# A change to a kernel

A Trainium2 kernel in raw Bass. Each change is traced through the code before it is run; then its result is given, and at the end why.

## The inputs

From the reference program:

~~~python
D_MODEL = 1024
BATCH = 1
SEQ = 512
DEPTH = 1
N_MIXERS = 2
N_HYENA_LAYERS = (DEPTH + N_MIXERS - 1) // N_MIXERS
N_NA_LAYERS = DEPTH // N_MIXERS
GRID_W = 64
RMS_EPS = 1e-6
HY_SHORT_CONV = 3
HY_EMB_DIM = 33
HY_N_BANDS = (HY_EMB_DIM - 1) // 2
HY_FILTER_WIDTH = 64
HY_FAST_DECAY_PCT = 0.3
HY_SLOW_DECAY_PCT = 1.5
HY_DECAY_TARGET = 1e-2
NA_HEADS = 16
NA_HEAD_DIM = D_MODEL // NA_HEADS
NA_KH = 8
NA_KW = 16
FFN_HIDDEN = -(-8 * D_MODEL // (3 * 256)) * 256
DEPTH_2 = 2
CHUNK = 64
N_MEM = 256
A_GROUPS = 4
A_GROUP_DIM = 128
A_WIDTH = A_GROUPS * A_GROUP_DIM
A_BLOCK = 128
FOX_HEADS = 8
FOX_HEAD_DIM = 64
FOX_WIDTH = FOX_HEADS * FOX_HEAD_DIM
Q_BLOCK = 128
POOL_WINDOWS = (2, 4, 8, 16)
POOL_GROUP_DIM = 128
POOL_WIDTH = len(POOL_WINDOWS) * POOL_GROUP_DIM
CONV_WIDTH = 512
CONV_K = 3
MIX_WIDTH = 1024
EVEN_IN = 2 * A_WIDTH + 3 * FOX_WIDTH + FOX_HEADS
ODD_IN = POOL_WIDTH + 3 * CONV_WIDTH
XA_HEADS = 4
XA_HEAD_DIM = 128
XA_WIDTH = XA_HEADS * XA_HEAD_DIM
def setup_inputs(seed=0):
    out = dict(first_inputs(seed))
    for name, value in second_inputs(seed + 1).items():
        if name != "x":
            out[name + "_2"] = value
    return out
def setup_inputs(seed=0):
    import zlib
    import numpy as np
    out = dict(_drawn_inputs(seed))
    spreads = {}
    factors = {'norm_ffn': 2.74,
     'hy_f_b1': 8.0,
     'hy_f_b2': 8.0,
     'hy_f_b3': 8.0,
     'hy_f_freq': 8.0,
     'g_xa_2': 8.0,
     'g_mem_2': 5.503,
     'xa_gq_2': 8.0,
     'xa_gk_2': 8.0,
     'e_g_qn_2': 6.017,
     'e_g_kn_2': 5.236,
     'o_s_pool_2': 2.932}
    for name, (base, spread) in spreads.items():
        noise = np.random.default_rng([zlib.crc32(name.encode()), seed]).standard_normal(out[name].shape)
        drawn = base * np.exp(spread * noise) if base else spread * noise
        out[name] = __import__('jax').numpy.asarray(drawn.astype(out[name].dtype))
    for name, factor in factors.items():
        out[name] = (out[name] * factor).astype(out[name].dtype)
    return out
~~~

## The kernel

This version passes the check below. Parts that the changes do not touch are left out, as marked.

~~~python
import math
from contextlib import ExitStack, contextmanager
import numpy as np
import concourse.bass as bass
from concourse import mybir
P = 128
T = 512
D = 1024
KT = D // P
TT = T // P
FF = -(-(8 * D) // (3 * 256)) * 256
FT = FF // P
# ... lines 13 to 19 left out
XH, XD = 4, 128
# ... lines 21 to 40 left out
COL, NCOL = param_columns()
# ... lines 42 to 87 left out
    order = [("S", 0, j) for j in range(tiles)]
# ... lines 89 to 95 left out
TAPS_AFTER = {2: (0, 0), 3: (0, 1), 4: (0, 2), 5: (0, 3), 7: (1, 0), 8: (1, 1), 9: (1, 2), 10: (1, 3)}
# ... lines 97 to 108 left out
class Count:
    def __init__(self, sem, step=1):
        self.sem, self.step, self.n, self.i, self.per = sem, step, 0, None, 0
# ... lines 112 to 114 left out
    def next(self, k=1):
        self.n += k
        return self.value()
@contextmanager
def counted_loop(eng, trips, counts):
    start = {c: c.n for c in counts}
    with eng.Fori(0, trips) as i:
        for c, per in counts.items():
            c.i, c.per = i, per
        yield i
    for c, per in counts.items():
        assert c.n - start[c] == per, (c.sem, c.n - start[c], per)
        c.i, c.n = None, c.n + per * (trips - 1)
def build(nc, ins, out):
# ... lines 129 to 145 left out
    param = at("param", [P, NCOL])
    ca = at("const_a_sb", [P, NCA])
    small = at("small", [P, 136])
# ... lines 149 to 156 left out
    a_hi = at("a_hi", [P, KT, T], F32R)
    a_lo = at("a_lo", [P, KT, T], F32R)
    tmp = [at(f"tmp{i}", [P, T]) for i in range(5)]
    rstd = at("rstd", [P, T])
    sumsq_at = base[0]
    sumsq = at("sumsq", [P, T])
    sq_at = base[0]
    sq = at("sq", [P, T])
# ... lines 165 to 169 left out
    def par(name, k=0, rows=P):
        return param[0:rows, COL[name] + k:COL[name] + k + 1]
# ... lines 172 to 248 left out
    late, _ = area(u_at)
# ... lines 250 to 283 left out
    acc = ctx.enter_context(nc.psum_tensor("acc", [P, 4, 512], F32))
    aux = ctx.enter_context(nc.psum_tensor("aux", [P, 4, 512], F32))
    def sem(name):
        return ctx.enter_context(nc.semaphore(name))
# ... lines 288 to 293 left out
    acc_free = sem("acc_free")
# ... lines 295 to 349 left out
    def _(pe):
        lo_seen, acc_freed, aux_freed = Count(w_lo_ready), Count(acc_free), Count(aux_free)
        inputs, squares = Count(pe_input), Count(sq_ready)
        n_acc, n_aux, scores = [0], [0], [0]
        def block_done(outs):
            block_outs.append(outs + scores[0] if outs else 0)
            if outs:
                scores[0] = 0
        def open_acc(name=None):
            acc_mark[name] = n_acc[0]
            if n_acc[0] >= 4:
                pe.wait_ge(acc_free, acc_freed.next())
            n_acc[0] += 1
            return acc[:, (n_acc[0] - 1) % 4, :]
        def open_aux(name=None):
            if n_aux[0] >= 4:
                pe.wait_ge(aux_free, aux_freed.next())
# ... lines 367 to 371 left out
        def operand(k=1):
            pe.wait_ge(pe_input, inputs.next(k))
        def second_half():
            pe.wait_ge(w_lo_ready, lo_seen.next())
        def block_in(k, width, whole=False):
            pe.wait_ge(w_lo_ready, lo_seen.next(2 if whole else 1))
            s = len(block_outs) % 2
            return [w[s][:, 0:k * width].rearrange("p (k c) -> p k c", k=k) for w in (w_hi, w_lo)]
        def exact(o, l_hi, l_lo, r_hi, r_lo, start, stop):
            nc.tensor.matmul(o, l_hi, r_hi, start=start, stop=False)
            nc.tensor.matmul(o, l_hi, r_lo, start=False, stop=False)
# ... lines 383 to 395 stand in the diff
                    last = exact(bank[0:rows, 0:n], wh[:, k, cs], wl[:, k, cs], r_hi[:, k, 0:n], r_lo[:, k, 0:n],
                                 k == 0, k == kt - 1)
                last.then_inc(acc_ready, 1)
                if between and o == 0:
                    between()
            block_done(outs)
        def token_blocks(l_hi, l_lo, tiles, name=None, between=None):
            banks = []
            for b in range(2):
                wh, wl = block_in(4, 512)
                for t in range(tiles):
                    if b == 0:
                        banks.append(open_acc((name, t)))
                    for k in range(4):
                        if t == 0 and k == 2:
                            second_half()
                        ts = slice(t * P, (t + 1) * P)
# ... lines 413 to 416 left out
                if b == 0:
                    last.then_inc(w_passed, 1)
                block_done(tiles if b else 0)
                if between and b == 0:
# ... lines 421 to 427 stand in the diff
            bank = open_aux("stats_columns")
            for j, s in enumerate(sums):
                for t in range(TT):
                    last = nc.tensor.matmul(bank[:, TT * j + t:TT * j + t + 1], s[:, t * P:(t + 1) * P], ones[:, 0:1],
# ... lines 432 to 439 left out
        def plain(name, l, r, rows=P, n=T):
            bank = open_aux(name)
            nc.tensor.matmul(bank[0:rows, 0:n], l, r, start=True, stop=True).then_inc(aux_ready, 1)
        def out_projection(r_hi, r_lo, ready=0, after_first=None):
            for j in range(4):
                wide_block(r_hi, r_lo, wait_from=ready if j == 0 else KT)
# ... lines 446 to 452 left out
        def layer(j):
            if j:
                pe.wait_ge(sine_ready, j)
            plain(("layer", j), (fw1, fw2, fw3)[j][:, :], (hbuf if j else feat)[:, :], rows=64)
        pe.wait_ge(in_ident, 16)
        pe.wait_ge(in_gain, 16)
        transposes("gain", [row_a[0:8, :]])
        for k in range(KT):
# ... lines 461 to 474 left out
        def x_stats():
            aux_result(("x", KT - 1))
            stats(wait=False)
        for b in range(12):
            between = {0: x_stats, 1: lambda: layer(1), 2: lambda: layer(2)}.get(b)
            if b - 1 in TAPS_AFTER:
                between = lambda b=b: taps(*TAPS_AFTER[b - 1])
            wide_block(a_hi, a_lo, between=between, wait_from=0 if b == 0 else KT)
# ... lines 483 to 507 left out
        def tap_norms():
            pe.wait_ge(tap_sum, 2 * TT)
            for h, sums in enumerate((sumsq, sq)):
# ... lines 511 to 515 left out
        def inverse(half):
            wh, wl = block_in(4, T, whole=True)
            banks = [open_acc() for _ in range(4)]
            for j in range(2):
                operand()
                for ct in range(4):
                    cs = slice(ct * P, (ct + 1) * P)
                    for odd in range(2):
                        ns = slice(256 * odd, 256 * (odd + 1))
# ... lines 525 to 532 left out
                elif j == 0:
                    pe.wait_ge(in_x_again, 16)
                    for k in range(KT):
                        transposes(("x again", k), [x_again[:, t, k * P:(k + 1) * P] for t in range(TT)])
            block_done(4)
        signal(0)
        forward(0)
        inverse(0)
        forward(1)
        operand(4)
# ... lines 543 to 549 stand in the diff
                    wide_block(a_hi, a_lo)
            block_outs.extend([2, 2] * (FT // 2 - 2))
            n_acc[0] += 4 * (FT // 2 - 2)
            h_in = [0]
            for pair in range(4):
                banks = []
                for k0, k1 in DOWN:
                    wh, wl = block_in(k1 - k0, 256)
                    for o in range(2):
                        if k0 == 0:
                            banks.append(open_acc())
                        cs = slice(o * P, (o + 1) * P)
                        for k in range(k0, k1):
                            if h_in[0] == k:
                                operand()
                                h_in[0] += 1
                            if o == 0 and k - k0 == 4:
                                second_half()
                            last = exact(banks[o], wh[:, k - k0, cs], wl[:, k - k0, cs], h_hi[:, k, :], h_lo[:, k, :],
                                         k == 0, k == FT - 1)
                        if k1 == FT:
                            last.then_inc(acc_ready, 1)
                    if k1 != FT:
                        last.then_inc(w_passed, 1)
                    block_done(2 if k1 == FT else 0)
        swiglu()
        def even_stats():
            stats()
            stats(tmp[4], wait=False)
            stats_columns(sumsq, tmp[4])
        def gmlp(g):
            bank = open_aux(("gmlp", g))
            for t in range(TT):
# ... lines 583 to 589 stand in the diff
        token_blocks(a_hi, a_lo, TT)
        for _ in range(2):
            wide_block(a_hi, a_lo)
        operand(2)
        for g in range(4):
            gmlp(g)
        for _ in range(2):
            wide_block(a_hi, a_lo)
        bank = open_aux("qk_stats")
        for i in range(8):
            pe.wait_ge(sq_ready, squares.next())
# ... lines 601 to 603 left out
        wide_block(a_hi, a_lo, outs=1, rows=8)
        token_blocks(a_hi, a_lo, TT)
        operand(5)
        for i in (0, 4, 1, 5, 2, 6, 3, 7):
            plain(("head_scale", i), cb_e[0:16, P * i:P * (i + 1)], tmp[4][0:16, :])
        for what, h, qt in FOX_ORDER:
            i, rows = h // 2, slice(64 * (h % 2), 64 * (h % 2) + 64)
            if what == "S":
# ... lines 612 to 616 left out
                nc.tensor.matmul(bank[:, 0:n], q_t[rows, i, qt * P:n], k_t[rows, i, 0:n], start=True, stop=False)
# ... lines 618 to 621 left out
            elif what == "T":
                acc_result(("S", h, qt))
                transposes(("T", h, qt), [prob_e[qt][:, kt * P:(kt + 1) * P] for kt in range(qt + 1)])
            else:
                aux_result(("T", h, TT - 1))
                bank = open_aux(("O", h))
                for kt in range(TT):
                    last = nc.tensor.matmul(bank[:, kt * P:T], v_tok[:, kt, i * P:(i + 1) * P], pt_e[:, kt, kt * P:T],
                                            start=kt == 0, stop=kt == TT - 1)
                last.then_inc(aux_ready, 1)
        out_projection(ye_hi, ye_lo, ready=4, after_first=lambda: memory_transposes(0))
        def cross(layer):
            def key_transposes():
                operand()
                for m in range(2):
                    acc_result((("key", layer), m))
                    transposes(("key", layer, m), [k_tok[:, m, h * P:(h + 1) * P] for h in range(XH)])
            def query_columns():
                bank = open_aux("query_columns")
                for h in range(XH):
                    pe.wait_ge(sq_ready, squares.next())
                    for t in range(TT):
                        nc.tensor.matmul(bank[:, TT * h + t:TT * h + t + 1], sq_xq[:, h, t * P:(t + 1) * P], ones[:, 0:1],
                                         start=True, stop=True)
                for t in range(TT):
                    last = nc.tensor.matmul(bank[:, 16 + t:17 + t], sumsq[:, t * P:(t + 1) * P], ones[:, 0:1],
# ... lines 648 to 651 left out
            wide_block(a_hi, a_lo, wait_from=0, name=("query", layer, 0))
            key_transposes()
            wide_block(a_hi, a_lo, name=("query", layer, 1))
            token_blocks(m_hi, m_lo, 2, name=("value", layer), between=query_columns)
            for what, h, j in CROSS_ORDER:
                if what == "S":
# ... lines 658 to 662 left out
                    for e in range(2):
                        qs = slice((2 * j + e) * P, (2 * j + e + 1) * P)
# ... lines 665 to 671 left out
                else:
# ... lines 673 to 675 left out
                    hs = slice(h * P, (h + 1) * P)
# ... lines 677 to 679 left out
                                     m == 0, m == 1)
                    last.then_inc(aux_ready, 1)
            aux_result(("cross", layer, "O", XH - 1, 0))
            for _ in range(2):
# ... lines 684 to 690 stand in the diff
                operand()
                plain(("pool", g), w_pool[:, g, :], pooled[g][:, :])
        pe.wait_ge(in_pool, 16)
        for j in range(2):
            wide_block(a_hi, a_lo)
            wide_block(a_hi, a_lo)
            if j == 0:
                pool_products(range(4))
            wide_block(a_hi, a_lo)
        out_projection(yo_hi, yo_lo, ready=4, after_first=lambda: memory_transposes(1))
        cross(1)
        swiglu()
        for k in range(KT):
            pe.wait_ge(acc_free, n_acc[0] - KT + 1 + k)
            transposes(("out", k), [x[:, k, t * P:(t + 1) * P] for t in range(TT)])
    @block.vector
    def _(dve):
        V = nc.vector
        acc_done, acc_read = Count(acc_ready), Count(acc_free)
        aux_done, aux_read = Count(aux_ready), Count(aux_free)
        to_act, from_act, to_pe, steps = Count(act_input), Count(act_result), Count(pe_input), Count(dve_step)
        n_acc, n_aux = [0], [0]
# ... lines 713 to 715 left out
        def settle():
            if newest[0].n:
                dve.wait_ge(newest[0].sem, newest[0].value())
        def signal_with(ins, counter):
            ins.then_inc(counter.sem, 1)
            counter.next()
            newest[0] = counter
        def step(ins):
            signal_with(ins, steps)
            settle()
        def for_act(ins):
            signal_with(ins, to_act)
        def for_pe(ins):
            signal_with(ins, to_pe)
        def acted(k=1):
            dve.wait_ge(act_result, from_act.next(k))
        def take_acc():
            settle()
            dve.wait_ge(acc_ready, acc_done.next())
            n_acc[0] += 1
            return acc[:, (n_acc[0] - 1) % 4, :]
        def free_acc(ins, again=False):
            signal_with(ins, acc_read)
            if again:
                settle()
        def take_aux():
            settle()
            dve.wait_ge(aux_ready, aux_done.next())
            n_aux[0] += 1
            return aux[:, (n_aux[0] - 1) % 4, :]
        def free_aux(ins, again=False):
            signal_with(ins, aux_read)
            if again:
                settle()
        def inverse_root(dst, src, n, scratch, psum, eps):
            half, t = scratch
            first = V.tensor_scalar(half, src, 0.5 / n, 0.5 * eps, ALU.mult, ALU.add)
            if psum:
                free_aux(first, again=True)
            else:
                step(first)
            step(V.tensor_scalar(dst.bitcast(I32), half.bitcast(I32), -0.5, float(0x5F3759DF - (1 << 22) - (1 << 31)),
                                 ALU.mult, ALU.add))
            for n_step in range(3):
                step(V.tensor_tensor(t, dst, dst, ALU.mult))
                step(V.tensor_tensor(t, t, half, ALU.mult))
                yield V.scalar_tensor_tensor(dst, t, 1.5, dst, ALU.subtract, ALU.mult)
        def root(dst, src, n, scratch, psum=True, last=step, eps=EPS):
            for j, ins in enumerate(inverse_root(dst, src, n, scratch, psum, eps)):
                (last if j == 2 else step)(ins)
        NEWTON = (tmp[2][:, :], tmp[3][:, :])
        def stats():
# ... lines 768 to 779 stand in the diff
                last(V.tensor_copy(sums[:, :], square[:, :]))
# ... lines 781 to 792 stand in the diff
            bank, gain = take_aux(), par("norm_mix", k)
            acted()
            for_pe(V.scalar_tensor_tensor(a_lo[:, k, :], bank, gain, a_hi[:, k, :].bitcast(F32), ALU.mult, ALU.subtract))
            add_square(k, sumsq, tmp[k % 2], last=free_aux)
        free_aux(V.tensor_copy(param[:, :], take_aux()[:, 0:NCOL]), again=True)
        step(V.tensor_copy(alt_r[:, :], c("alt", P)))
        def layer_argument(j):
            bank = take_aux()
            free_aux(V.tensor_scalar(hbuf[:, :], bank[0:64, :], par("hy_f_b%d" % (j + 1), rows=64),
                                     par("hy_f_freq", rows=64), ALU.add, ALU.mult), again=True)
            magic = 1.5 * 2.0 ** 23
            step(V.tensor_scalar(kbuf[:, :], hbuf[:, :], 1.0 / (2 * math.pi), magic, ALU.mult, ALU.add))
            step(V.tensor_scalar(kbuf[:, :], kbuf[:, :], -magic, None, ALU.add))
            for part in TWO_PI:
                step(V.scalar_tensor_tensor(hbuf[:, :], kbuf[:, :], -part, hbuf[:, :], ALU.mult, ALU.add))
            for_act(V.tensor_scalar(hbuf[:, :], hbuf[:, :], PI_BELOW, -PI_BELOW, ALU.min, ALU.max))
        layer_argument(0)
        def convolved(part, ct, e):
            z, t = zbuf[e], tmp[e]
            acted()
            row = part * KT + ct
            step(V.scalar_tensor_tensor(t[:, :], z[:, 1:T + 1], par("hy_conv_w", 24 + row), t[:, :],
                                        ALU.mult, ALU.add))
            dst = (x0[:, ct, :], s_t[:, ct, :], t[:, :])[part]
            step(V.scalar_tensor_tensor(dst, z[:, 2:T + 2], par("hy_conv_w", 48 + row), t[:, :],
                                        ALU.mult, ALU.add))
            if part == 2:
                last = for_act if ct == KT - 1 else step
                last(V.tensor_tensor(s_t[:, ct, :], t[:, :], s_t[:, ct, :], ALU.mult))
        def taps(half, n):
            acted()
            if (half, n) != (0, 0):
                dve.wait_ge(tap_sum, taps_summed.next())
# ... lines 826 to 853 left out
        def forward(half):
            for f in range(4):
# ... lines 856 to 888 left out
                V.tensor_tensor(y_raw[:, j, :], re, p0, ALU.add)
                V.tensor_tensor(y_raw[:, 4 + j, :], re, p0, ALU.subtract)
                V.tensor_tensor(y_raw[:, 2 + j, :], im, p1, ALU.subtract)
                last = V.tensor_tensor(y_raw[:, 6 + j, :], im, p1, ALU.add)
# ... lines 893 to 896 left out
                for_act(last)
                if f == 3:
                    spectrum_low_halves(1)
        def spectrum_low_halves(j):
            acted()
            for t in (j, 2 + j, 4 + j, 6 + j):
                ins = V.tensor_tensor(y_lo[:, t, :], y_raw[:, t, :], y_hi[:, t, :].bitcast(F32), ALU.subtract)
            for_pe(ins)
        def inverse(half):
            for ct in range(4):
                k = 4 * half + ct
                t = tmp[ct % 2][:, :]
                free_acc(V.tensor_scalar(t.rearrange("p (n two) -> p two n", two=2),
                                         take_acc().rearrange("p (two n) -> p two n", two=2),
                                         small[:, 32 + k:33 + k], None, ALU.mult), again=True)
                step(V.scalar_tensor_tensor(t, s_t[:, k, :], par("hy_skip", k), t, ALU.mult, ALU.add))
                for_act(V.tensor_tensor(t, t, x0[:, k, :], ALU.mult))
                acted()
# ... lines 915 to 917 left out
        for half in range(2):
            free_aux(V.reciprocal(small[:, 32 + 4 * half:36 + 4 * half], take_aux()[:, 0:4]), again=True)
        signal(1)
        inverse(0)
        forward(1)
# ... lines 923 to 932 stand in the diff
            for j in range(2):
                acted()
                free_acc(V.tensor_tensor(tmp[2 + j][:, :], take_acc(), rstd[:, :], ALU.mult), again=True)
                for_act(V.tensor_tensor(tmp[2 + j][:, :], tmp[2 + j][:, :], tmp[j][:, :], ALU.mult))
            for j in range(2):
                acted()
                halve(h_hi[:, first + j, :], h_lo[:, first + j, :], tmp[2 + j][:, :])
        def swiglu(finish):
            stats()
            hidden_pair(0)
            with counted_loop(dve, FT // 2 - 1, {acc_done: 4, acc_read: 4, to_act: 2, from_act: 4, to_pe: 2}) as i:
# ... lines 944 to 959 stand in the diff
        s1, s12 = tmp[0][:, :], tmp[1][:, :]
        free_aux(V.tensor_copy(s1, take_aux()), again=True)
        free_aux(V.scalar_tensor_tensor(s12, s1, EPS, take_aux(), ALU.mult, ALU.add), again=True)
        root(rstd[:, :], s12, D, NEWTON, psum=False, eps=EPS * EPS)
        free_aux(V.tensor_copy(small[:, 44:52], take_aux()[:, 0:8]), again=True)
        step(V.tensor_copy(rms1[:, :], s1))
        for i in range(4):
            free_acc(V.tensor_tensor(tmp[i % 2][:, :], take_acc(), rstd[:, :], ALU.mult))
            acted()
        free_aux(V.tensor_copy(w_sp[:, :, :].rearrange("p g t -> p (g t)"), take_aux()), again=True)
        for_pe(V.memset(w_sp[CH:P, :, 0:CH], 0.0))
        root(rms1[:, :], rms1[:, :], D, NEWTON, psum=False)
        for k in range(KT):
            step(V.scalar_tensor_tensor(x[:, k, :], x[:, k, :], par("norm_final", k), rms1[:, :], ALU.mult, ALU.mult))
        step(V.scalar_tensor_tensor(small[:, 48:52], small[:, 44:48], EPS, small[:, 48:52], ALU.mult, ALU.add))
        root(rcol, small[:, 48:52], D, (small[:, 52:56], small[:, 56:60]), psum=False, eps=EPS * EPS)
        for t in range(TT):
            free_acc(V.tensor_scalar(tmp[t % 2][:, :], take_acc(), rcol[:, t:t + 1], None, ALU.mult))
            acted()
            step(V.tensor_reduce(small[:, 56 + 4 * t:60 + 4 * t], tmp[2][:, :].rearrange("p (g c) -> p g c", g=4),
                                 axis=AX.X, op=ALU.add))
# ... lines 981 to 986 left out
        for_pe(ins)
        for i in range(4):
            free_acc(V.tensor_tensor(q_t[:, i, :], take_acc(), rstd[:, :], ALU.mult))
        for g in range(4):
            t0, t1 = tmp[0][:, :], tmp[1][:, :]
            free_aux(V.tensor_tensor(t0.rearrange("p (n t) -> p n t", n=TT), take_aux().rearrange("p (n t) -> p n t", n=TT),
                                     bs_bc[:, g:g + 1, :].to_broadcast([P, TT, P]), ALU.add), again=True)
# ... lines 994 to 1026 left out
        for what, h, qt in FOX_ORDER:
# ... lines 1028 to 1038 left out
            else:
# ... lines 1040 to 1042 left out
                rows = slice(64 * (h % 2), 64 * (h % 2) + 64)
# ... lines 1044 to 1047 left out
        def memory(layer):
            acted()
            step(V.tensor_scalar(small[:, 28:30], small[:, 22:24], EPS / D, EPS * EPS, ALU.mult, ALU.add))
            root(small[:, 20:22], small[:, 22:24], D, (small[:, 24:26], small[:, 26:28]), psum=False)
            for j in range(4):
                bank = take_aux()
                acted()
                for e in range(2):
                    k = 2 * j + e
                    ins = V.scalar_tensor_tensor(m_lo[:, k, :], bank[:, e * M:(e + 1) * M], par("g_mem_2", 8 * layer + k),
                                                 m_hi[:, k, :].bitcast(F32), ALU.mult, ALU.subtract)
                free_aux(ins)
# ... lines 1060 to 1062 left out
        def cross(layer):
# ... lines 1064 to 1074 left out
            for m in range(2):
                scale = small[:, 32 + 4 * m:36 + 4 * m].rearrange("p (h one) -> p h one", one=1).to_broadcast([P, XH, P])
# ... lines 1077 to 1103 left out
            def normalize_pending():
                while pending:
                    h, j = pending.pop()
                    i = (2 * h + j) % 4
                    dve.wait_ge(exp_ready, exps.next())
# ... lines 1109 to 1185 left out
        def last_residual():
            for k in range(KT):
                free_acc(V.tensor_tensor(x[:, k, :], x[:, k, :], take_acc(), ALU.add))
        swiglu(last_residual)
        for k in range(KT):
            free_aux(V.tensor_copy(o_tok[:, :, k * P:(k + 1) * P], take_aux().rearrange("p (t c) -> p t c", t=TT)))
    @block.scalar
    def _(act):
        S = nc.scalar
        evac, results, steps, inputs = Count(acc_free), Count(act_result), Count(act_step), Count(act_input)
# ... lines 1196 to 1198 left out
        def split_next():
            b = n_split[0]
            if b >= len(block_outs):
                return
            act.wait_ge(raw_ready[b % 2], raw[b % 2].next())
            if b >= 2:
                outs = block_outs[b - 2]
                if outs:
                    act.wait_ge(acc_ready, outs_done.next(outs))
                else:
                    act.wait_ge(w_passed, passed.next())
            for half in BLK_HALVES:
                S.activation(w_hi[b % 2][:, half], w_raw[b % 2][:, half], ACT.Copy).then_inc(w_hi_ready, 1)
            n_split[0] += 1
        def result(ins):
            ins.then_inc(act_result, 1)
        def step(ins):
            ins.then_inc(act_step, 1)
            act.wait_ge(act_step, steps.next())
        def given(k=1):
# ... lines 1219 to 1233 stand in the diff
        act.dma_start(row_a[0:8, :], ins["norm_mix"].rearrange("a (r c) -> (a r) c", c=P)).then_inc(in_gain, 16)
        def sine(j):
            given()
            S.activation(h3[:, :] if j == 2 else hbuf[:, :], hbuf[:, :], ACT.Sin).then_inc(sine_ready, 1)
        for k in range(KT):
            if k == 3:
                split_next()
# ... lines 1241 to 1244 left out
            S.activation(tmp[k % 2][:, :], aux[:, n % 4, :], ACT.Square)
            if k == 0:
                act.wait_ge(aux_free, n)
            result(S.activation(a_hi[:, k, :], aux[:, n % 4, :], ACT.Copy, scale=par("norm_mix", k)))
        split_next()
        sine(0)
        def windows(half, n):
# ... lines 1252 to 1254 left out
            for r in range(2):
                ins_ = S.activation(window[r][:, :], decay[:, r, :], ACT.Exp, scale=c("negt", 1, n))
            result(ins_)
        def even_odd_hi(n):
            S.activation(e_hi[:, n, :], eo[:, 0, n, :], ACT.Copy)
            S.activation(o_hi[:, n, :], eo[:, 1, n, :], ACT.Copy).then_inc(eo_hi_ready, 1)
        def tap_halves(half, n):
            given()
# ... lines 1263 to 1268 left out
        for b in range(12):
            j, part = b // 3, b % 3
            for e in range(2):
# ... lines 1272 to 1277 left out
                result(S.activation(t[:, :], z[:, 0:T], ACT.Identity, bias=par("hy_conv_b", row),
                                    scale=par("hy_conv_w", row)))
# ... lines 1280 to 1285 left out
        def signal(half):
            for t in range(TT):
                act.wait_ge(aux_ready, mark[("s", half, t)] + 1)
                n = mark[("s", half, t)]
                result(S.activation(s_hi[:, t, :], aux[:, n % 4, :], ACT.Copy))
        def forward(half):
            for j in range(2):
                evac.next(4)
                if (half, j) == (1, 1):
                    evacuated()
                    act.dma_start(x_again[:, :, :], ins["x"][0].rearrange("(t p) d -> p t d", p=P)).then_inc(in_x_again, 16)
                    evac.next(3)
                else:
                    evac.next(4)
                split_next()
# ... lines 1301 to 1303 left out
                given()
                for t in (j, 2 + j, 4 + j, 6 + j):
                    ins_ = S.activation(y_hi[:, t, :], y_raw[:, t, :], ACT.Copy)
                result(ins_)
        def inverse(half):
            for ct in range(4):
                if ct == 3:
                    split_next()
                evac.next()
                given()
                result(S.activation(c_hi[:, 4 * half + ct, :], tmp[ct % 2][:, :], ACT.Copy))
        given()
        act.wait_ge(tap_sum, 2 * TT)
        signal(0)
        forward(0)
        signal(1)
# ... lines 1320 to 1326 stand in the diff
                    split_next()
                evacuated()
                result(S.activation(tmp[j][:, :], tmp[j][:, :], ACT.Silu))
            for j in range(2):
                if j:
                    split_next()
                evac.next()
                given()
                result(S.activation(h_hi[:, first + j, :], tmp[2 + j][:, :], ACT.Copy))
        def swiglu(each):
            hidden_pair(0)
            before = n_split[0]
            with counted_loop(act, FT // 2 - 1, {raw[0]: 1, raw[1]: 1, outs_done: 4, evac: 4, inputs: 2}) as i:
                hidden_pair(2 * i + 2)
            n_split[0] = before + 2 * (FT // 2 - 1)
            for pair in range(4):
# ... lines 1343 to 1356 stand in the diff
                          ins["e_b_s_2"].rearrange("a g t -> a (g t)").to_broadcast([P, T])),
                         (cb_e[:, :], ins["const_b"][:, 0:1024]),
                         (small[0:8, 0:1], ins["e_b_f_2"].rearrange("a h -> h a"))):
            act.dma_start(dst, src).then_inc(in_even, 16)
        for i in range(4):
            if i % 2:
                split_next()
            evacuated()
            result(S.activation(u_t[:, i, :], tmp[i % 2][:, :], ACT.Gelu_apprx_tanh))
        split_next()
        for t in range(TT):
            if t == TT - 1:
                split_next()
            evacuated()
            step(S.activation(g_tok[:, t, :], tmp[t % 2][:, :], ACT.Gelu_apprx_tanh))
            result(S.activation(tmp[2][:, :], g_tok[:, t, :], ACT.Square))
        def squares(dst, src):
            for i in range(4):
                if i % 2:
                    split_next()
                evacuated()
                S.activation(dst[:, i, :], src[:, i, :], ACT.Square).then_inc(sq_ready, 1)
        squares(sq_q, q_t)
        for g in range(4):
            given()
            result(S.activation(ye_hi[:, g, :], tmp[1][:, :], ACT.Copy))
        squares(sq_k, k_t)
        split_next()
        evac.next()
        given()
        step(S.activation(tmp[1][0:8, :], tmp[0][0:8, :], ACT.Abs))
        step(S.activation(tmp[2][0:8, :], tmp[1][0:8, :], ACT.Exp, scale=-1.0))
        result(S.activation(tmp[2][0:8, :], tmp[2][0:8, :], ACT.Ln, bias=1.0))
        given()
        for j in range(2):
            act.dma_start(tmp[2 + j][0:8, :], ins["const_b"][0:8, 1024 + j * T:1024 + (j + 1) * T]).then_inc(in_sel, 16)
        for _ in range(2):
            split_next()
        evac.next(4)
        for what, h, qt in FOX_ORDER:
            if what == "S":
                given()
                evac.next()
                result(S.activation(prob_e[qt][:, :], acc[:, acc_mark[("S", h, qt)] % 4, 0:P * (qt + 1)], ACT.Exp,
# ... lines 1401 to 1403 left out
        def memory(layer):
            act.wait_ge(in_mem[layer], 16)
            for m in range(2):
                ins_ = S.activation(xq_hi[:, 2 * m:2 * m + 2, :].rearrange("p a b -> p (a b)"), mem[:, m, :], ACT.Square,
                                    accum_out=small[:, 22 + m:23 + m])
            result(ins_)
            for j in range(4):
                n = mark[("mem", layer, j)]
                act.wait_ge(aux_ready, n + 1)
                for e in range(2):
                    k = 2 * j + e
                    ins_ = S.activation(m_hi[:, k, :], aux[:, n % 4, e * M:(e + 1) * M], ACT.Copy,
# ... lines 1416 to 1422 stand in the diff
                act.wait_ge(acc_ready, n + 1)
                return acc[:, n % 4, :]
            def aux_bank(name):
                n = mark[name]
                act.wait_ge(aux_ready, n + 1)
                return aux[:, n % 4, :]
            def query(i):
                bank = acc_bank((("query", layer, i // 2), i % 2))
                S.activation(sq_xq[:, i, :], bank, ACT.Square).then_inc(sq_ready, 1)
                result(S.activation(xq_hi[:, i, :], bank, ACT.Copy))
            split_next()
            for m in range(2):
                result(S.activation(tmp[m][:, :], acc_bank((("key", layer), m)), ACT.Square))
            split_next()
            query(0)
            query(1)
            split_next()
            for m in range(2):
                bank = aux_bank(("key", layer, m))
                result(S.activation(xk_hi[:, :, m * P:(m + 1) * P], bank.rearrange("p (h c) -> p h c", h=XH), ACT.Copy,
                                    scale=small[:, 1:2]))
            query(2)
            query(3)
            split_next()
            split_next()
            for m in range(2):
                result(S.activation(xv_hi[:, m, :], acc_bank((("value", layer), m)), ACT.Copy, scale=small[:, 20 + m:21 + m]))
            split_next()
            evac.next(8)
            for what, h, j in CROSS_ORDER:
                if what == "S":
                    given()
                    evac.next()
                    i = (2 * h + j) % 4
                    bank = acc_bank(("cross", layer, h, j))
                    for e in range(2):
                        c = 4 * h + 2 * j + e
                        ins_ = S.activation(xp[i][:, e, :], bank[:, e * M:(e + 1) * M], ACT.Exp,
                                            scale=small[:, 96 + c:97 + c], bias=small[:, 88 + 2 * i + e:89 + 2 * i + e],
                                            accum_out=small[:, 8 + 2 * i + e:9 + 2 * i + e])
                    ins_.then_inc(exp_ready, 1)
                elif what == "T":
                    bank = aux_bank(("cross", layer, what, h, j))
# ... lines 1466 to 1474 stand in the diff
        evac.next(4)
        for j in range(2):
            split_next()
            split_next()
            evac.next(4)
            if j == 0:
                for g in range(4):
                    n = mark[("pool", g)]
                    act.wait_ge(aux_ready, n + 1)
                    result(S.activation(yo_hi[:, g, :], aux[:, n % 4, :], ACT.Copy, scale=par("o_s_pool_2", g)))
            for e in range(2):
                if e:
                    split_next()
                evac.next()
# ... lines 1489 to 1497 stand in the diff
            nc.gpsimd.memset(w_raw[s][:, :], 0.0).then_inc(raw_clear, 1)
        hi_seen = Count(w_hi_ready)
        def lo_half(s):
            for half in BLK_HALVES:
                pool.wait_ge(w_hi_ready, hi_seen.next())
                nc.gpsimd.tensor_tensor(w_lo[s][:, half], w_raw[s][:, half], w_hi[s][:, half].bitcast(F32), ALU.subtract)\
                    .then_inc(w_lo_ready, 1)
        def add_taps(sums, first):
            pool.wait_ge(tap_abs, abs_seen.next())
            if first:
                nc.gpsimd.tensor_tensor(sums[:, :], tap[0][:, :], tap[1][:, :], ALU.add).then_inc(tap_sum, 1)
            else:
                nc.gpsimd.tensor_tensor(sums[:, :], sums[:, :], tap[0][:, :], ALU.add).then_inc(pool_step, 1)
                pool.wait_ge(pool_step, steps.next())
                nc.gpsimd.tensor_tensor(sums[:, :], sums[:, :], tap[1][:, :], ALU.add).then_inc(tap_sum, 1)
        def even_odd_lo(n):
            pool.wait_ge(eo_hi_ready, eo_seen.next())
            for hi, lo, j in ((e_hi, e_lo, 0), (o_hi, o_lo, 1)):
                nc.gpsimd.tensor_tensor(lo[:, n, :], eo[:, j, n, :], hi[:, n, :].bitcast(F32), ALU.subtract)\
# ... lines 1517 to 1520 left out
        for b in range(12):
            if b - 1 in TAPS_AFTER:
                half, n = TAPS_AFTER[b - 1]
                add_taps((sumsq, sq)[half], n == 0)
# ... lines 1525 to 1538 left out
    def _(sp):
        lo_seen = Count(w_lo_ready)
        def load(src, k):
            s = n_blocks[0] % 2
            if n_blocks[0] >= 2:
                sp.wait_ge(w_lo_ready, lo_seen.next(2))
# ... lines 1545 to 1549 left out
        def rows(w):
# ... lines 1551 to 1556 left out
        def swiglu(gate, up, down):
            for j, w in enumerate((gate, up)):
                wide(w, 0)
            n = n_blocks[0]
            with counted_loop(sp, FT // 2 - 1, {lo_seen: 4}) as i:
                for w in (gate, up):
                    load(rows(w)[:, :, bass.ds(i * 256 + 256, 256)], KT)
            n_blocks[0] = n + 2 * (FT // 2 - 1)
            for pair in range(4):
                for k0, k1 in DOWN:
                    wide(down, 256 * pair, k0=k0, k1=k1)
# ... lines 1568 to 1620 left out
        sp.wait_ge(out_done, 16 * KT)
    ctx.close()
def kernel(**inputs):
# ... lines 1624 to 1628 left out
    arrays, ins = {}, {}
    given = {n: _np.ascontiguousarray(a) for n, a in inputs.items() if not n.startswith("na_")}
    for name, a in {**given, **shape_constants()}.items():
        arrays[f"in_{name}"] = a
        ins[name] = nc.dram_tensor(f"in_{name}", a.shape, _mybir.dt.from_np(a.dtype), kind="ExternalInput").ap()
# ... lines 1634 to 1637 left out
~~~

## The check

Each version is built for the chip and then run in the instruction-level simulator with its race detector on. The run must end, and the outputs must be finite and agree with the reference within bounds. A version can fail by a data race, a semaphore race, a deadlock, NaN or inf, wrong values, a read of memory that it has not written, or a refusal by the build. The simulator fills memory that was never written with NaN and refuses most reads of bytes that still belong to an earlier tile. The race detector takes semaphore waits and drains, with what follows from them, as order. Queue order serves between TensorE's matmuls and transposes, except in the row-tile case below; on another engine it does not order a compute instruction's write after an earlier compute instruction's read, whatever the distance. It also counts as data races, when nothing orders them, two engines on one PSUM bank and 32-partition quadrant, reads included; two matmuls from different row tiles of one tiling mode into one bank and quadrant; and two Pool instructions in which different Q7 cores both read or both write the same 16 partitions, the cores being counted from each operand's start partition. A wait on an engine's compute instruction covers its earlier compute instructions. Most reads of SBUF or PSUM bytes last written under another tensor's name are refused, padding included.

## Change 1, to the kernel above

~~~diff
--- before.py
+++ after.py
@@ -383,13 +383,16 @@
             return nc.tensor.matmul(o, l_lo, r_hi, start=False, stop=stop)
         def acc_result(name):
             pe.wait_ge(acc_free, acc_mark[name] + 1)
-        def wide_block(r_hi, r_lo, kt=KT, outs=2, between=None, wait_from=KT, n=T, rows=P, name=None):
+        def wide_block(r_hi, r_lo, kt=KT, outs=2, between=None, wait_from=KT, n=T, rows=P, name=None,
+                       inside=None):
             wh, wl = block_in(kt, rows * outs, whole=kt * rows * outs <= HALF_BLK)
             for o in range(outs):
                 bank = open_acc((name, o))
                 for k in range(kt):
                     if k >= wait_from and o == 0:
                         operand()
+                    if inside and o == 1 and k == kt // 2:
+                        inside()
                     if o == 0 and k * rows * outs == HALF_BLK:
                         second_half()
                     cs = slice(o * rows, (o + 1) * rows)
@@ -421,7 +424,7 @@
                     between()
         def stats(sums=sumsq, wait=True):
             if wait:
-                operand()
+                pe.wait_ge(acc_free, n_acc[0] - 2)
             bank = open_aux("stats")
             nc.tensor.matmul(bank, ones[:, :], sums[:, :], start=True, stop=True).then_inc(aux_ready, 1)
         def stats_columns(*sums):
@@ -543,7 +546,7 @@
         inverse(1)
         out_projection(c_hi, c_lo, ready=4)
         def swiglu():
-            wide_block(a_hi, a_lo, between=stats, wait_from=0)
+            wide_block(a_hi, a_lo, inside=stats, wait_from=0)
             wide_block(a_hi, a_lo)
             with counted_loop(pe, FT // 2 - 1, {lo_seen: 4, acc_freed: 4}):
                 for _ in range(2):
@@ -583,7 +586,7 @@
                 last = nc.tensor.matmul(bank[:, t * P:(t + 1) * P], g_tok[:, t, g * P:(g + 1) * P], w_sp[:, g, :],
                                         start=True, stop=True)
             last.then_inc(aux_ready, 1)
-        wide_block(a_hi, a_lo, between=even_stats, wait_from=0)
+        wide_block(a_hi, a_lo, inside=even_stats, wait_from=0)
         wide_block(a_hi, a_lo)
         pe.wait_ge(in_even, 16 * 5)
         transposes("w_sp", [w_sp[:, g, :] for g in range(4)])
@@ -684,7 +687,7 @@
                 wide_block(xo_hi, xo_lo, kt=4, outs=4)
         cross(0)
         swiglu()
-        wide_block(a_hi, a_lo, between=stats, wait_from=0)
+        wide_block(a_hi, a_lo, inside=stats, wait_from=0)
         wide_block(a_hi, a_lo)
         def pool_products(gs):
             for g in gs:
@@ -768,12 +771,17 @@
             root(rstd[:, :], take_aux(), D, NEWTON)
         def halve(hi, lo, src, last=for_pe):
             last(V.tensor_tensor(lo, src, hi.bitcast(F32), ALU.subtract))
-        def operand(k, gain):
-            step(V.tensor_scalar(a_hi[:, k, :], x[:, k, :], gain, None, ALU.mult))
+        def operand_low(k, gain):
+            acted()
             for_pe(V.scalar_tensor_tensor(a_lo[:, k, :], x[:, k, :], gain, a_hi[:, k, :].bitcast(F32),
                                           ALU.mult, ALU.subtract))
+        def squares_of(k, bank):
             acted()
-            add_square(k, sumsq, sq)
+            if k == 0:
+                ins = V.tensor_copy(sumsq[:, :], bank)
+            else:
+                ins = V.tensor_tensor(sumsq[:, :], sumsq[:, :], bank, ALU.add)
+            free_acc(ins, again=True)
         def add_square(k, sums, square, last=None):
             last = last or (for_pe if k == KT - 1 else step)
             if k == 0:
@@ -781,12 +789,22 @@
             else:
                 last(V.tensor_tensor(sums[:, :], sums[:, :], square[:, :], ALU.add))
         def residual(next_gain, after_second=None):
+            add = lambda k, bank: V.tensor_tensor(x[:, k, :], x[:, k, :], bank, ALU.add)
+            normed_sum(add, next_gain, after_second)
+        def normed_sum(add, next_gain, after_second=None):
+            late = []
             for k in range(KT):
                 bank = take_acc()
-                free_acc(V.tensor_tensor(x[:, k, :], x[:, k, :], bank, ALU.add), again=True)
-                operand(k, par(*next_gain(k)))
+                for_act(add(k, bank))
+                settle()
+                if late:
+                    squares_of(*late.pop())
+                operand_low(k, par(*next_gain(k)))
+                late.append((k, bank))
                 if k == 1 and after_second:
+                    squares_of(*late.pop())
                     after_second()
+            squares_of(*late.pop())
         step(V.memset(ones[:, :], 1.0))
         free_aux(V.tensor_copy(param[:, 0:8], take_aux()[:, 0:8]), again=True)
         for k in range(KT):
@@ -923,10 +941,8 @@
         for k in range(KT):
             free_aux(V.tensor_copy(x[:, k, :], take_aux()))
         inverse(1)
-        for k in range(KT):
-            bank = take_acc()
-            free_acc(V.scalar_tensor_tensor(x[:, k, :], bank, par("hy_b_out", k), x[:, k, :], ALU.add, ALU.add), again=True)
-            operand(k, par("norm_ffn", k))
+        normed_sum(lambda k, bank: V.scalar_tensor_tensor(x[:, k, :], bank, par("hy_b_out", k), x[:, k, :], ALU.add, ALU.add),
+                   lambda k: ("norm_ffn", k))
         def hidden_pair(first):
             for j in range(2):
                 free_acc(V.tensor_tensor(tmp[j][:, :], take_acc(), rstd[:, :], ALU.mult))
@@ -944,16 +960,22 @@
                 hidden_pair(2 * i + 2)
             finish()
         def final_residual():
+            gains = slice(COL["norm_final"], COL["norm_final"] + KT), slice(COL["g_mix_2"], COL["g_mix_2"] + KT)
+            step(V.tensor_tensor(small[:, 80:80 + KT], param[:, gains[0]], param[:, gains[1]], ALU.mult))
+            late = []
             for k in range(KT):
-                free_acc(V.tensor_tensor(x[:, k, :], x[:, k, :], take_acc(), ALU.add), again=True)
-                step(V.tensor_tensor(small[:, 80 + k:81 + k], par("norm_final", k), par("g_mix_2", k), ALU.mult))
-                gain = small[:, 80 + k:81 + k]
-                step(V.tensor_scalar(a_hi[:, k, :], x[:, k, :], gain, None, ALU.mult))
-                for_pe(V.scalar_tensor_tensor(a_lo[:, k, :], x[:, k, :], gain, a_hi[:, k, :].bitcast(F32),
-                                              ALU.mult, ALU.subtract))
-                acted()
-                add_square(k, tmp[4], tmp[3], last=step)
-                add_square(k, sumsq, sq)
+                bank = take_acc()
+                for_act(V.tensor_tensor(x[:, k, :], x[:, k, :], bank, ALU.add))
+                settle()
+                if late:
+                    squares_of(*late.pop())
+                    add_square(k - 1, tmp[4], tmp[(k - 1) % 2], last=step)
+                operand_low(k, small[:, 80 + k:81 + k])
+                late.append((k, bank))
+            k, bank = late.pop()
+            acted()
+            add_square(k, tmp[4], tmp[k % 2], last=step)
+            free_acc(V.tensor_tensor(sumsq[:, :], sumsq[:, :], bank, ALU.add), again=True)
         swiglu(final_residual)
         rcol = small[:, 40:44]
         rms1 = tmp[4]
@@ -1219,15 +1241,20 @@
             act.wait_ge(act_input, inputs.next(k))
         def evacuated(k=1):
             act.wait_ge(acc_free, evac.next(k))
-        def square(k):
-            result(S.activation(sq[:, :], x[:, k, :], ACT.Square))
-        def residual(blocks=4, per=2, after_second=None):
+        def new_x(k, gain, also=None):
+            bank = acc[:, evac.n % 4, :]
+            evac.next()
+            given()
+            result(S.activation(a_hi[:, k, :], x[:, k, :], ACT.Copy, scale=gain))
+            if also:
+                also(k)
+            result(S.activation(bank, x[:, k, :], ACT.Square))
+        def residual(gain, blocks=4, per=2, after_second=None):
             for b in range(blocks):
                 for k in range(per * b, per * (b + 1)):
+                    new_x(k, par(*gain(k)))
                     if k == per * (b + 1) - 1:
                         split_next()
-                    evacuated()
-                    square(k)
                     if k == 1 and after_second:
                         after_second()
         act.dma_start(ca[:, 0:P], ins["const_a"][:, 0:P]).then_inc(in_ident, 16)
@@ -1320,7 +1347,7 @@
         inverse(0)
         forward(1)
         inverse(1)
-        residual()
+        residual(lambda k: ("norm_ffn", k))
         def hidden_pair(first):
             for j in range(2):
                 if j:
@@ -1343,14 +1370,11 @@
                 split_next()
                 split_next()
                 for k in (2 * pair, 2 * pair + 1):
-                    if k % 2:
-                        split_next()
-                    evacuated()
                     each(k)
+                split_next()
         def final_square(k):
-            S.activation(tmp[3][:, :], x[:, k, :], ACT.Square, scale=par("norm_final", k))
-            square(k)
-        swiglu(final_square)
+            S.activation(tmp[k % 2][:, :], x[:, k, :], ACT.Square, scale=par("norm_final", k))
+        swiglu(lambda k: new_x(k, small[:, 80 + k:81 + k], also=final_square))
         for dst, src in ((w_sp[:, :, :], ins["e_w_s_2"][0].rearrange("g t s -> t g s")),
                          (gv_bc[:, :], ins["e_g_v_2"].to_broadcast([P, T])),
                          (bs_bc[:, :, :].rearrange("p g t -> p (g t)"),
@@ -1416,7 +1440,7 @@
                                         scale=par("g_mem_2", 8 * layer + k))
                 result(ins_)
         load_memory(0)
-        residual(after_second=lambda: memory(0))
+        residual(lambda k: ("g_xa_2", k), after_second=lambda: memory(0))
         def cross(layer):
             def acc_bank(name):
                 n = acc_mark[name]
@@ -1466,9 +1490,9 @@
                     result(S.activation(xpt_hi[h % 2][:, :, j * M:(j + 1) * M], bank.rearrange("p (m q) -> p m q", m=2), ACT.Copy))
                 else:
                     result(S.activation(xo_hi[:, h, :], aux_bank(("cross", layer, what, h, 0)), ACT.Copy))
-            residual(blocks=2, per=4)
+            residual(lambda k: ("g_ffn_2", 8 * layer + k), blocks=2, per=4)
         cross(0)
-        swiglu(square)
+        swiglu(lambda k: new_x(k, par("g_mix_2", 8 + k)))
         act.dma_start(w_pool[:, :, :], ins["o_w_pool_2"][0].rearrange("g c d -> c g d")).then_inc(in_pool, 16)
         split_next()
         split_next()
@@ -1489,9 +1513,9 @@
                 given()
                 result(S.activation(yo_hi[:, 4 + 2 * j + e, :], tmp[2 + e][:, :], ACT.Copy))
         load_memory(1)
-        residual(after_second=lambda: memory(1))
+        residual(lambda k: ("g_xa_2", 8 + k), after_second=lambda: memory(1))
         cross(1)
-        swiglu(lambda k: None)
+        swiglu(lambda k: evacuated())
     @block.gpsimd
     def _(pool):
         for s in range(2):
~~~

### Trace

1. The diff, hunk by hunk.
- PE `wide_block` gains `inside`, called at `o == 1 and k == kt // 2`.
- PE `stats` replaces `operand()` (semaphore `pe_input`) by `pe.wait_ge(acc_free, n_acc[0] - 2)`.
- PE `swiglu`, the even entry and the odd entry use `inside=` in place of `between=`.
- DVE `operand` becomes `operand_low`, which waits on ACT's `a_hi` and emits one `for_pe`, and `squares_of`, which reads a PSUM bank, updates `sumsq` and does `free_acc`.
- DVE `residual` becomes `normed_sum`, with `late` carrying (k, bank). The Hyena residual uses it as well.
- DVE `final_residual` computes `small[:, 80:88]` once and keeps `tmp[4]` for the second sum.
- ACT `new_x` writes `a_hi[:, k, :]` and writes the square into `acc[:, evac.n % 4, :]`. `residual` takes a gain, and `split_next` moves later.
- ACT `final_square` now writes `tmp[k % 2]`. Callers pass gains, and the last `swiglu` passes `evacuated()`.

2. Does `stats` wait for the right value? Inside a two-output block at `o == 1`, both banks are open. If N banks were opened before the block, `n_acc[0] - 2` is N, so the wait asks for every earlier free. The last `squares_of` of the residual makes free N, after `sumsq` has its eighth term. The loop adjustment has FT = 22: the traced body opens 4, then `4 * (FT // 2 - 2)` = 36 are added, giving 40 for ten trips. The value is exact.

3. Can that wait block the PE in a cycle? Free N needs ACT's square of k = 7, which needs `given()` from the DVE's add on a bank the PE already completed. Nothing there needs the new block. No cycle arises.

4. Results order between ACT and DVE. ACT emits a_hi0, sq0, a_hi1, sq1 and so on. DVE takes a_hi0 in `operand_low(0)`; at k = 1 it adds, takes sq0, then a_hi1; at k = 7 it takes sq6, a_hi7, then sq7 after the loop. With `after_second`, sq1 is taken at k = 1 before `memory`, and `late` is then empty at k = 2. ACT also finishes `new_x(1)` before `memory(0)`. The order agrees.

5. PSUM conflict on the square's bank? `bank = acc[:, evac.n % 4, :]` is taken before `evac.next()`, so it is the bank of the current k. ACT writes after `given()`, and that increment is attached to the DVE add that read the bank, so the bank is quiet. DVE reads it again only after `acted()`, and the PE reopens it only after `free_acc`. Other engines work on other banks. The write is fp32, a 4-byte dtype as the Trainium skill's PSUM page requires of ScalarE, and `sumsq + bank` has one PSUM input. These accesses are ordered.

6. `a_hi` overwritten by ACT while the PE still reads an earlier operand? DVE had waited `acc_ready` of the output block, which follows all those matmuls, before its `for_act`. That order passes through to ACT.

7. `final_square` and `tmp[k % 2]`: at k = 2 ACT writes `tmp[0]` after `given()`, and DVE had read `tmp[0]` for k = 0 in its iteration k = 1, before signalling k = 2. `add_square` at k = 0 reads `tmp[0]` after sq0's result, which covers the earlier activation. The last `tmp[4]` addition is a `step` before the last `free_acc`, so `even_stats` sees both sums. `small[:, 80:88]` is stepped before the first `for_act`.

8. Moved `split_next`: the output block's weights are split ahead. After `new_x(1)` ACT waits on block b-2's outputs, which precede it. In the down pairs two splits come before the two `each` calls and one after; the waiting is only later, and banks of the pair complete on blocks already split. No cycle is visible.

9. Balance of `pe_input`, since a `for_pe` vanished. Before, each residual emitted eight for `a_lo` and a ninth from `add_square(k, sumsq, sq)`, whose default was `for_pe if k == KT - 1 else step`. Now `squares_of` signals only `acc_free`: eight per residual.
- Before `swiglu`, even entry and odd entry: `wide_block(..., wait_from=0)` takes eight and `stats` took the ninth. The diff removes both sides, so these balance.
- After the two `out_projection(..., after_first=memory_transposes)` residuals the consumer is `cross(layer)`, which never calls `stats`. There `wide_block(a_hi, a_lo, wait_from=0, name=("query", layer, 0))` takes eight, and `key_transposes` then does `operand()`.

10. Does that `operand()` stand for the ninth signal? It is followed by `acc_result((("key", layer), m))` for each m, which by itself orders `k_tok` if `k_tok` is written by the evacuating instruction, so it is likely not for `k_tok`. `query_columns` reads `sumsq` later, and some wait had to cover it. The deciding DVE lines 1064 to 1103 and PE lines 648 to 651 are left out. Whichever PE wait was the ninth's, the diff changes none in `cross`, while the DVE supply before it falls by one.

11. Following the count in `cross(0)`. Let the residual end at value B + 8, where it used to be B + 9. The PE takes B + 1 to B + 8 in the query block, then `key_transposes` waits for B + 9. The DVE's next `for_pe` must supply it. The ACT order is key squares, `query(0)`, `query(1)`, then `xk_hi` from `aux_bank(("key", layer, m))`, which needs the transposes behind the stalled wait. If DVE's next `for_pe` comes with or after the key low halves, the DVE and PE wait on each other. If a query low half signals `pe_input` earlier, the wait passes but the shift stays.

12. Does the shift heal? Later entries balance by themselves: `stats` lost its `operand()` with its signal. `cross(1)` removes another signal, making the PE two ahead. If the old counts were exact, some later `operand()` asks for a value never reached. A surplus in the old supply would be the only escape, and the printed sections (`operand(2)` for the `w_sp` memset and the value tile, `wait_from=ready` 4) are counted without slack.

13. Weighing. The PSUM squares, the `tmp` reuse and the new `stats` wait all close. The missing ninth `pe_input` before each `cross` does not: PE is expected to stop in `key_transposes` of layer 0, or at latest at a later `operand()`. The forecast is a deadlock, with the left-out lines of `cross` as the remaining doubt.

Verdict before the run: it deadlocks (chance of passing: 17 in 100).

### Result

The version deadlocked.

~~~text
DeadlockException: Deadlock detected!
simulate(): machine quiescent with 12 timeline(s) still parked — deadlock:
  Core 0: PE waits for DVE, DVE waits for PE.
  The program has branches, so an instruction said to be still to come may never run.
  Core 0: PE is stuck at I-4027 (EventSemaphore, just before kernel.py:441): pe_input (Sem120) is 77 and must be >= 78. DVE I-9434 (TensorScalarPtr, kernel.py:776) would add 1, but comes 102 instructions after I-9251, where DVE is stuck; 47 more instructions would add to it.
  Core 0: DVE is stuck at I-9251 (EventSemaphore, just before kernel.py:1110): aux_ready (Sem108) is 110 and must be >= 111. PE I-4031 (Matmult, kernel.py:441) would add 1, but comes 4 instructions after I-4027, where PE is stuck; 48 more instructions would add to it.
  Core 0: SP is stuck at I-
~~~

## Trying a fix

Steps 9 to 11 found it: PE's `pe_input` wait for 78 is likely `operand()` in `key_transposes`; 77 ends the eight low halves, and DVE, parked on `aux_ready` 111, offers nothing sooner. `sumsq` needs its order from `acc_free` instead. SP's line is cut.

~~~diff
--- before.py
+++ after.py
@@ -636,5 +636,5 @@
         def cross(layer):
             def key_transposes():
-                operand()
+                pe.wait_ge(acc_free, n_acc[0] - 2)
                 for m in range(2):
                     acc_result((("key", layer), m))
~~~

At `key_transposes` the two query banks are the newest, so `n_acc[0] - 2` counts every earlier free, the residual's last one after `sumsq` included. Both calls of `cross` then take the eight signals supplied. The key banks were likely opened just before the query's, so the wait asks no more than `acc_result` does. The remaining risk is a race or a count in left-out lines past the stop, or in the second layer. Chance of passing: 80 in 100.

The patched version passed the check.

The run confirms that the patched version ends with the right values and no race; it was not run on a chip. The patch cures the fault and gives up no part of the change. Its wait is likely redundant beside `acc_result`, if the key banks open just before the query's, which is a guess at left-out lines. `cross(1)` shares the mended function. No hunk was tested alone.

## Why change 1 failed

The rule that decides is that a counted wait needs an increment which is not itself behind that wait; it comes from the code and the message. Before the change, the residual's `add_square` signal matched the wait in `key_transposes` and ordered `sumsq`. The Trainium skill's page on debugging hangs lists unsatisfiable waits as a cause, so a chip would likely hang too; this was not run.

The trace in hindsight. The forecast was right, by the right cause. Step 9 decided it with its count, and step 11 followed the lock through the key transposes. Step 11 left two branches open because the DVE part of `cross` is left out. The message settles them: the next `pe_input` increment in DVE's stream is in `operand_low` of a later residual, so the query low halves do not let the wait pass. Step 10's "likely not for `k_tok`" was a guess; the patched version, which has no `pe_input` wait there, bears it out. Step 12's claim that other sections are "counted without slack" rested partly on left-out lines; the message, with `pe_input` at 77 against 78, rules out a surplus before the stop, and the end of the patched run rules out a shortage after it. Step 8 closed the moved `split_next` with part of the lines unseen; the patched version keeps that move and passes.

To carry over. When a change takes a signal off a semaphore, list every consumer of its count, including those in functions the diff does not touch. Check that each lost increment is made up by another one or that the values the later waits ask for fall by as much, and that any order still needed from the old wait comes from somewhere else.
